# Moving the HGRN2 rounds one slot earlier and giving the branch's output normalisation its own slot before the attention ticks

A Trainium2 kernel in raw Bass, reviewed for correctness before it was run.

## The reference

~~~python
import math
import jax, jax.numpy as jnp
from jax import lax
import numpy as np
D_MODEL = 1024
BATCH = 1
SEQ = 512
DEPTH = 1
HEAD_DIM = 64
A_HEADS = 6
A_PATTERNS = ((128, 1), (512, 4), (2048, 16))
A_BLOCK = 128
B_HEADS = 4
B_KEY_DIM = 128
B_VAL_DIM = 64
B_CHUNK = 64
C_HEADS = 6
C_BLOCK = 256
C_TOPK = 3
C_QCHUNK = 32
N_BUCKETS = 32
MAX_DISTANCE = 2048
D_FF = 2816
CONV_WIDTH = 3
PLE_DIM = 256
EPS = 1e-6
NEG_BIG = -1e30
A_WIDTH = A_HEADS * HEAD_DIM
B_QK_WIDTH = B_HEADS * B_KEY_DIM
B_V_WIDTH = B_HEADS * B_VAL_DIM
C_WIDTH = C_HEADS * HEAD_DIM
MIX_WIDTH = A_WIDTH + B_V_WIDTH + C_WIDTH
IN_SPLIT_SIZES = (A_WIDTH, A_WIDTH, A_WIDTH, B_QK_WIDTH, B_QK_WIDTH, B_V_WIDTH, B_V_WIDTH, C_WIDTH, C_WIDTH, C_WIDTH)
IN_WIDTH = sum(IN_SPLIT_SIZES)
kernel_name = 'hybrid_dilated_hgrn2_moba_convffn'
def rms_norm(x, g):
    xf = x.astype(jnp.float32)
    y = xf * lax.rsqrt(jnp.mean(xf * xf, axis=-1, keepdims=True) + EPS)
    return (y * g.astype(jnp.float32)).astype(x.dtype)
def rel_bucket(dist):
    max_exact = N_BUCKETS // 2
    d = jnp.maximum(dist, 0)
    df = jnp.maximum(d, max_exact).astype(jnp.float32)
    large = max_exact + (jnp.log(df / max_exact) / math.log(MAX_DISTANCE / max_exact)
                         * (N_BUCKETS - max_exact)).astype(jnp.int32)
    large = jnp.minimum(large, N_BUCKETS - 1)
    return jnp.where(d < max_exact, d, large)
def dilated_branch(q, k, v, bias_table, window, dilation):
    Bsz, T, H, E = q.shape
    span = dilation * A_BLOCK
    Tp = -(-T // span) * span
    nb = Tp // span
    def to_blocks(a):
        a = jnp.pad(a, ((0, 0), (0, Tp - T), (0, 0), (0, 0)))
        a = a.reshape(Bsz, Tp // dilation, dilation, H, E).transpose(0, 2, 1, 3, 4)
        return a.reshape(Bsz, dilation, nb, A_BLOCK, H, E)
    def with_prev(a):
        prev = jnp.pad(a[:, :, :-1], ((0, 0), (0, 0), (1, 0), (0, 0), (0, 0), (0, 0)))
        return jnp.concatenate([prev, a], axis=3)
    qs = to_blocks(q)
    kk = with_prev(to_blocks(k))
    vv = with_prev(to_blocks(v))
    max_step = window // dilation
    qi = jnp.arange(A_BLOCK)[:, None]
    kj = jnp.arange(2 * A_BLOCK)[None, :]
    delta = qi + A_BLOCK - kj
    band = (delta >= 0) & (delta <= max_step)
    blk = jnp.arange(nb)[:, None, None]
    valid = band[None] & ((blk > 0) | (kj[None] >= A_BLOCK))
    bias = bias_table[:, rel_bucket(delta * dilation)]
    s = jnp.einsum('brnqhe,brnkhe->brnhqk', qs, kk) * (E ** -0.5) + bias
    s = jnp.where(valid[:, None], s, NEG_BIG)
    m = lax.stop_gradient(jnp.max(s, axis=-1, keepdims=True))
    pexp = jnp.exp(s - m)
    den = jnp.sum(pexp, axis=-1, keepdims=True)
    o = jnp.einsum('brnhqk,brnkhe->brnqhe', pexp / den, vv)
    lse = (m + jnp.log(den))[..., 0].transpose(0, 1, 2, 4, 3)
    def from_blocks(a):
        a = a.reshape((Bsz, dilation, nb * A_BLOCK) + a.shape[4:])
        a = jnp.swapaxes(a, 1, 2).reshape((Bsz, Tp) + a.shape[3:])
        return a[:, :T]
    return from_blocks(o), from_blocks(lse)
def dilated_attention(q, k, v, bias_table):
    outs, lses = [], []
    for window, dilation in A_PATTERNS:
        o, lse = dilated_branch(q, k, v, bias_table, window, dilation)
        outs.append(o)
        lses.append(lse)
    w = jax.nn.softmax(jnp.stack(lses, axis=0), axis=0)
    return jnp.einsum('gbth,gbthe->bthe', w, jnp.stack(outs, axis=0))
def hgrn2(q, z, i, g, lb, gnorm):
    Bsz, T, H, K = q.shape
    V = i.shape[-1]
    lb = lb.reshape(H, K)
    q = jax.nn.silu(q)
    sig = jax.nn.sigmoid(z)
    f = lb + (1.0 - lb) * sig
    log_f = jnp.log(jnp.maximum(f, 1e-30))
    kin = (1.0 - lb) * (1.0 - sig)
    Tp = -(-T // B_CHUNK) * B_CHUNK
    nc = Tp // B_CHUNK
    def chunks(a):
        a = jnp.pad(a, ((0, 0), (0, Tp - T), (0, 0), (0, 0)))
        return a.reshape(Bsz, nc, B_CHUNK, H, a.shape[-1]).transpose(1, 0, 3, 2, 4)
    causal = jnp.tril(jnp.ones((B_CHUNK, B_CHUNK), bool))[:, :, None]
    def step(S, xs):
        qc, kc, vc, gc = xs
        b = jnp.cumsum(gc, axis=2)
        diff = b[:, :, :, None, :] - b[:, :, None, :, :]
        decay = jnp.exp(jnp.where(causal, jnp.minimum(diff, 0.0), NEG_BIG))
        attn = jnp.einsum('bhik,bhjk,bhijk->bhij', qc, kc, decay)
        o = (jnp.einsum('bhij,bhjv->bhiv', attn, vc)
             + jnp.einsum('bhik,bhkv->bhiv', qc * jnp.exp(b), S))
        b_last = b[:, :, -1:, :]
        S = (jnp.exp(b_last[:, :, 0, :, None]) * S
             + jnp.einsum('bhjk,bhjv->bhkv', kc * jnp.exp(b_last - b), vc))
        return S, o
    S0 = jnp.zeros((Bsz, H, K, V), jnp.float32)
    _, o = lax.scan(step, S0, (chunks(q), chunks(kin), chunks(i), chunks(log_f)))
    o = o.transpose(1, 0, 3, 2, 4).reshape(Bsz, Tp, H, V)[:, :T]
    return rms_norm(o, gnorm) * jax.nn.silu(g)
def moba_attention(q, k, v, bias_table):
    Bsz, T, H, E = q.shape
    Tp = -(-T // C_BLOCK) * C_BLOCK
    nb = Tp // C_BLOCK
    topk = min(C_TOPK, nb)
    def heads_first(a):
        return jnp.pad(a, ((0, 0), (0, Tp - T), (0, 0), (0, 0))).transpose(0, 2, 1, 3)
    qh, kh, vh = heads_first(q), heads_first(k), heads_first(v)
    kb = kh.reshape(Bsz, H, nb, C_BLOCK, E)
    vb = vh.reshape(Bsz, H, nb, C_BLOCK, E)
    gate = jnp.einsum('bhte,bhne->bhtn', qh, jnp.mean(kb, axis=3))
    pos = jnp.arange(Tp)
    fully_past = jnp.arange(nb)[None, :] < (pos // C_BLOCK)[:, None]
    gate = jnp.where(fully_past, gate, NEG_BIG)
    gsel, idx = lax.top_k(gate, topk)
    sel_ok = gsel > 0.5 * NEG_BIG
    nq = Tp // C_QCHUNK
    def by_chunk(a):
        return a.reshape(Bsz, H, nq, C_QCHUNK, a.shape[-1]).transpose(2, 0, 1, 3, 4)
    bi = jnp.arange(Bsz)[:, None, None, None]
    hi = jnp.arange(H)[None, :, None, None]
    offs = jnp.arange(C_BLOCK)
    scale = E ** -0.5
    n_sel = topk * C_BLOCK
    def one_chunk(xs):
        qc, ic, okc, start = xs
        qpos = start + jnp.arange(C_QCHUNK)
        ksel = kb[bi, hi, ic]
        vsel = vb[bi, hi, ic]
        kpos = ic[..., None] * C_BLOCK + offs
        s_sel = (jnp.einsum('bhqe,bhqnle->bhqnl', qc, ksel) * scale
                 + bias_table[hi[..., None], rel_bucket(qpos[:, None, None] - kpos)])
        s_sel = jnp.where(okc[..., None], s_sel, NEG_BIG).reshape(Bsz, H, C_QCHUNK, n_sel)
        own = (start // C_BLOCK) * C_BLOCK
        kown = lax.dynamic_slice_in_dim(kh, own, C_BLOCK, axis=2)
        vown = lax.dynamic_slice_in_dim(vh, own, C_BLOCK, axis=2)
        rel = qpos[:, None] - (own + offs)[None, :]
        s_own = jnp.einsum('bhqe,bhle->bhql', qc, kown) * scale + bias_table[:, rel_bucket(rel)]
        s_own = jnp.where(rel >= 0, s_own, NEG_BIG)
        pr = jax.nn.softmax(jnp.concatenate([s_sel, s_own], axis=-1), axis=-1)
        return (jnp.einsum('bhqn,bhqne->bhqe', pr[..., :n_sel], vsel.reshape(Bsz, H, C_QCHUNK, n_sel, E))
                + jnp.einsum('bhql,bhle->bhqe', pr[..., n_sel:], vown))
    o = lax.map(one_chunk, (by_chunk(qh), by_chunk(idx), by_chunk(sel_ok), jnp.arange(nq) * C_QCHUNK))
    return o.transpose(1, 0, 3, 2, 4).reshape(Bsz, Tp, H, E)[:, :T]
def causal_dwconv(u, w, b):
    C = u.shape[-1]
    y = lax.conv_general_dilated(u, w[:, None, :].astype(u.dtype), window_strides=(1,),
                                 padding=((CONV_WIDTH - 1, 0),),
                                 dimension_numbers=('NWC', 'WIO', 'NWC'),
                                 feature_group_count=C)
    return y + b.astype(u.dtype)
def setup_inputs(seed: int = 0) -> dict:
    key = jax.random.key(seed)
    ks = jax.random.split(key, 17)
    f32 = jnp.float32
    def nrm(k, shape, scale):
        return jax.random.normal(k, shape, f32) * scale
    def gain(k, shape):
        return 1.0 + 0.02 * jax.random.normal(k, shape, f32)
    return {
        'x': nrm(ks[0], (BATCH, SEQ, D_MODEL), 1.0),
        'p': nrm(ks[1], (DEPTH, BATCH, SEQ, PLE_DIM), 1.0),
        'rel_bias': nrm(ks[2], (A_HEADS + C_HEADS, N_BUCKETS), 0.5),
        'norm_mix': gain(ks[3], (DEPTH, D_MODEL)),
        'w_in': nrm(ks[4], (DEPTH, D_MODEL, IN_WIDTH), D_MODEL ** -0.5),
        'w_out': nrm(ks[5], (DEPTH, MIX_WIDTH, D_MODEL), MIX_WIDTH ** -0.5),
        'lower_bounds': nrm(ks[6], (DEPTH, B_QK_WIDTH), 0.1),
        'hgrn_gnorm': gain(ks[7], (DEPTH, B_VAL_DIM)),
        'norm_ffn': gain(ks[8], (DEPTH, D_MODEL)),
        'w_up': nrm(ks[9], (DEPTH, D_MODEL, 2 * D_FF), D_MODEL ** -0.5),
        'conv_w': nrm(ks[10], (DEPTH, CONV_WIDTH, 2 * D_FF), CONV_WIDTH ** -0.5),
        'conv_b': nrm(ks[11], (DEPTH, 2 * D_FF), 0.01),
        'w_down': nrm(ks[12], (DEPTH, D_FF, D_MODEL), D_FF ** -0.5),
        'norm_ple': gain(ks[13], (DEPTH, D_MODEL)),
        'w_pe': nrm(ks[14], (DEPTH, PLE_DIM, D_MODEL), PLE_DIM ** -0.5),
        'w_pg': nrm(ks[15], (DEPTH, D_MODEL, D_MODEL), D_MODEL ** -0.5),
        'norm_final': gain(ks[16], (D_MODEL,)),
    }
def reference(x, p, rel_bias, norm_mix, w_in, w_out, lower_bounds, hgrn_gnorm, norm_ffn,
              w_up, conv_w, conv_b, w_down, norm_ple, w_pe, w_pg, norm_final):
    Bsz, T, _ = x.shape
    f32 = jnp.float32
    lb_sm = jax.nn.softmax(lower_bounds.astype(f32), axis=0)
    lb_all = jnp.cumsum(lb_sm, axis=0) - lb_sm[0]
    bias_a = rel_bias[:A_HEADS].astype(f32)
    bias_c = rel_bias[A_HEADS:].astype(f32)
    split_at = [int(s) for s in np.cumsum(IN_SPLIT_SIZES)[:-1]]
    for i in range(DEPTH):
        h = rms_norm(x, norm_mix[i])
        proj = (h @ w_in[i]).astype(f32)
        qa, ka, va, qb, fb, ib, gb, qc, kc, vc = jnp.split(proj, split_at, axis=-1)
        ya = dilated_attention(qa.reshape(Bsz, T, A_HEADS, HEAD_DIM), ka.reshape(Bsz, T, A_HEADS, HEAD_DIM),
                               va.reshape(Bsz, T, A_HEADS, HEAD_DIM), bias_a)
        yb = hgrn2(qb.reshape(Bsz, T, B_HEADS, B_KEY_DIM), fb.reshape(Bsz, T, B_HEADS, B_KEY_DIM),
                   ib.reshape(Bsz, T, B_HEADS, B_VAL_DIM), gb.reshape(Bsz, T, B_HEADS, B_VAL_DIM),
                   lb_all[i], hgrn_gnorm[i].astype(f32))
        yc = moba_attention(qc.reshape(Bsz, T, C_HEADS, HEAD_DIM), kc.reshape(Bsz, T, C_HEADS, HEAD_DIM),
                            vc.reshape(Bsz, T, C_HEADS, HEAD_DIM), bias_c)
        mix = jnp.concatenate([ya.reshape(Bsz, T, A_WIDTH), yb.reshape(Bsz, T, B_V_WIDTH),
                               yc.reshape(Bsz, T, C_WIDTH)], axis=-1).astype(x.dtype)
        x = x + mix @ w_out[i]
        h = rms_norm(x, norm_ffn[i])
        u = causal_dwconv(h @ w_up[i], conv_w[i], conv_b[i])
        ug, uv = jnp.split(u, 2, axis=-1)
        x = x + (jax.nn.silu(ug) * uv) @ w_down[i]
        gate = jax.nn.sigmoid(rms_norm(x, norm_ple[i]) @ w_pg[i])
        x = x + gate * (p[i].astype(x.dtype) @ w_pe[i])
    return rms_norm(x, norm_final)
_drawn_inputs = setup_inputs
def setup_inputs(seed=0):
    import zlib
    import numpy as np
    out = dict(_drawn_inputs(seed))
    spreads = {}
    factors = {'norm_mix': 6.067,
     'hgrn_gnorm': 8.0,
     'norm_ffn': 15.294,
     'conv_b': 29.46,
     'norm_ple': 200.0,
     'norm_final': 23.335,
     'w_pg': 22.928,
     'p': 8.0,
     'w_pe': 8.0}
    for name, (base, spread) in spreads.items():
        noise = np.random.default_rng([zlib.crc32(name.encode()), seed]).standard_normal(out[name].shape)
        drawn = base * np.exp(spread * noise) if base else spread * noise
        out[name] = __import__('jax').numpy.asarray(drawn.astype(out[name].dtype))
    for name, factor in factors.items():
        out[name] = (out[name] * factor).astype(out[name].dtype)
    return out
~~~

## The kernel before

This version passed the check below.

Parts that the change does not touch are left out, as marked.

~~~python
from contextlib import ExitStack
import numpy as np
import concourse.bass as bass
from concourse import mybir
ALU = mybir.AluOpType
ACT = mybir.ActivationFunctionType
F32 = mybir.dt.float32
F32R = mybir.dt.float32r
I32 = mybir.dt.int32
P = 128
SEQ = 512
D = 1024
KT = D // P
TT = SEQ // P
HEAD = 64
FF = 2816
FT = FF // P
PLE = 256
EPS = 1e-6
N_BUCKETS = 32
MAX_DISTANCE = 2048
HEADS = 12
PAIRS = HEADS // 2
B_HEADS = 4
LEVELS = 9
MASKED_LEVELS = 6
HALF_LEVEL = 7
TABLE = SEQ + P
LOG_FLOOR = float(np.log(1e-30))
SCALE = HEAD ** -0.5
NEG_BIG = -1e30
A_Q, A_K, A_V, B_Q, B_Z, B_I, B_G, C_Q, C_K, C_V = 0, 3, 6, 9, 13, 17, 19, 21, 24, 27
UNITS = []
GROUPS = []
def _unit(matrix, k0, nk, c0, nc=P):
    UNITS.append((matrix, k0, nk, c0, nc))
def _group(kind, index):
    GROUPS.append((kind, index, len(UNITS) - 1))
for _h in range(B_HEADS):
    _unit("w_in", 0, KT, (B_Z + _h) * P)
    _group("z", _h)
for _h in range(B_HEADS):
    _unit("w_in", 0, KT, (B_Q + _h) * P)
    _group("bq", _h)
# ... lines 45 to 54 left out
PROJ = len(UNITS)
for _f in range(KT):
    _unit("w_out", 0, KT, _f * P)
    _group("x", KT + _f)
UP = len(UNITS)
for _j in range(FT):
    _unit("w_up", 0, KT, _j * P)
    _group("gate", _j)
    _unit("w_up", 0, KT, FF + _j * P)
    _group("value", _j)
DOWN = len(UNITS)
for _f in range(KT):
    for _k0 in range(0, FT, KT):
        _unit("w_down", _k0, min(KT, FT - _k0), _f * P)
    _group("x", 2 * KT + _f)
PE_UNITS = len(UNITS)
for _c in range(2):
    _unit("w_pe", 0, PLE // P, _c * 512, 512)
PG = len(UNITS)
for _f in range(KT):
    _unit("w_pg", 0, KT, _f * P)
    _group("ple", _f)
N_UNITS = len(UNITS)
UP_PEELED, UP_ROUND = 8, 6
UP_PAIRS = UP_ROUND // 2
UP_ROUNDS = (2 * FT - UP_PEELED) // UP_ROUND
assert UP_PEELED + UP_ROUNDS * UP_ROUND == 2 * FT
RAW = 3
SPLIT = 3
TURN_LAG, VALUE_LAG = 4, 5
PROBS = 5
TURNED = 5
V_UNITS = [g[2] for g in GROUPS if g[0] == "v"]
ROUND_SLOT, ROUND_SLOTS = 9, 9
ROUNDS = 2 * (LEVELS + 1)
def rounds_in(slot):
    return [n for n in range(ROUNDS) if ROUND_SLOT + n * ROUND_SLOTS // ROUNDS == slot]
def fills_of(n):
    return [n] if n // 2 < LEVELS else [2 * n - 2 * LEVELS, 2 * n - 2 * LEVELS + 1]
def kept_after(fill):
    return fill + 1 + min(max(fill - 2 * HALF_LEVEL + 1, 0), 2)
FILLS = 2 * LEVELS + 4
B_OUT_SLOT = ROUND_SLOT + ROUND_SLOTS
STEPS = HEADS * TT
TICKS = STEPS + TURN_LAG
TICK_SLOTS = range(B_OUT_SLOT + 1, B_OUT_SLOT + 1 + TICKS // TT)
def tick_places(slot):
    return {PROJ - 1: (4, 5, 6, 7), PROJ: (1, 3, 4, 6), PROJ + 1: (0, 1, 2, 3)}.get(slot, (1, 3, 5, 7))
LAST_VALUES = 4
def values_place(slot):
    return 2
def ticks_in(slot):
    return [TT * TICK_SLOTS.index(slot) + i for i in range(TT)] if slot in TICK_SLOTS else []
def ticks_before_values(slot):
    here = sum(k <= values_place(slot) for k in tick_places(slot)) if slot in TICK_SLOTS else 0
    return TT * sum(s < slot for s in TICK_SLOTS) + here
def split_late(slot):
    return TICK_SLOTS[0] < slot < PROJ - 1
def head_of(n):
    return 2 * (n // (2 * TT)) + n % 2
def tile_of(n):
    return TT - 1 - n % (2 * TT) // 2
def rel_bucket(d):
    exact = N_BUCKETS // 2
    d = max(d, 0)
    if d < exact:
        return d
    return min(N_BUCKETS - 1, exact + int(np.log(d / exact) / np.log(MAX_DISTANCE / exact) * (N_BUCKETS - exact)))
def shape_constants():
    square = np.concatenate([np.eye(P), np.ones((P, P)), np.kron(np.eye(2), np.ones((HEAD, HEAD))), np.eye(P)[::-1]], 1)
    onehot = np.zeros((N_BUCKETS, TABLE))
    extra = np.full((HEADS, TABLE), NEG_BIG)
    for j in range(TABLE):
        d = SEQ - 1 - j
        onehot[rel_bucket(d), j] = 1
        if d >= 0:
            seen = (d <= 128) + (d % 4 == 0) + (d % 16 == 0)
# ... lines 132 to 145 left out
def build(nc, a, out):
    bias_dram = nc.dram_tensor("bias_table", [HEADS, TABLE], F32, kind="Internal").ap()
    with ExitStack() as ctx:
        def sb(name, shape, dt=F32, stack=ctx):
            return stack.enter_context(nc.sbuf_tensor(name, shape, dt))
        def sem(name):
            return ctx.enter_context(nc.semaphore(name))
# ... lines 153 to 181 left out
        b_kin, b_q = b_kq[:, 0, :, :], b_kq[:, 1, :, :]
        b_att = sb("b_att", [P, B_HEADS, 10 * P], F32, hgrn)
        b_chunk = sb("b_chunk", [P, 2, 2 * TT, HEAD], F32, hgrn)
        b_v = sb("b_v", [P, 2, TT, P], F32, hgrn)
# ... lines 186 to 222 left out
        banks = [ctx.enter_context(nc.psum_tensor(f"bank{i}", [P, 512], F32)) for i in range(8)]
        acc, score, turned, outs = banks[0:2], banks[2:4], banks[4:6], banks[6:8]
        PE_BANK = (2, 3, 6, 7)
        HALF_BANKS = ((banks[3], banks[7]), (banks[4], banks[5]))
# ... lines 227 to 241 left out
        squares_summed, root_chain, root_ready = sem("squares_summed"), sem("root_chain"), sem("root_ready")
        v_turned, v_ready = sem("v_turned"), sem("v_ready")
        z_chain, kin_arg, log_f, g_ready, kin_ready = (sem(s) for s in ("z_chain", "kin_arg", "log_f", "g_ready", "kin_ready"))
        f_ready, tot_ready, corner_zero, k_lo_blank = (sem(s) for s in ("f_ready", "tot_ready", "corner_zero", "k_lo_blank"))
        gate_ready, bq_ready = sem("gate_ready"), sem("bq_ready")
        qk_ready, b_spread = sem("qk_ready"), sem("b_spread")
        b_scored, b_kept, b_out, b_squared = (sem(s) for s in ("b_scored", "b_kept", "b_out", "b_squared"))
# ... lines 249 to 267 left out
        GROUP_OF = {g[2]: i for i, g in enumerate(GROUPS)}
        GROUP_AT = {(g[0], g[1]): i for i, g in enumerate(GROUPS)}
        def wait_taken(eng, group, rnd=0):
# ... lines 271 to 273 left out
            else:
                eng.wait_ge(acc_taken, rnd * UP_ROUND + sum(g[0] != "x" for g in GROUPS[:group + 1]))
        def tot_at(level):
            return 1024 - (2048 >> level)
# ... lines 278 to 283 left out
        ATT_AT = {(b, b): b for b in range(TT)}
        ATT_AT.update({(0, 1): 4, (2, 3): 5, (0, 2): 6, (0, 3): 7, (1, 2): 8, (1, 3): 9})
        def values_before_tick(m):
            return sum(ticks_before_values(u + 1) <= m for u in V_UNITS)
        w_dram = {name: a[name][0] for name in ("w_in", "w_out", "w_up", "w_down", "w_pe", "w_pg")}
        @block.sync
# ... lines 290 to 322 left out
                if u == PG + RAW:
                    sp.wait_ge(unit_done, PE_UNITS)
                    sp.dma_start(gain_row[:, :], a["norm_final"].rearrange("(o d) -> o d", o=1).to_broadcast([P, D]))\
                      .then_inc(gain_in, 16)
            for t, done, count in ((0, y_dve, 1), (1, y_act, 1), (2, y_dve, 2), (3, y_act, 2)):
                sp.wait_ge(done, count)
                sp.dma_start(out[0, t * P:(t + 1) * P, :], y_rows[:, t, :]).then_inc(stored, 16)
            sp.wait_ge(stored, 16 * TT)
        @block.tensor
        def _(pe):
            def products(bank, slot, k, nc_cols, c, x_hi, x_lo, first, last):
                at = k * nc_cols + c
                hi, lo = w_hi[:, slot, at:at + P], w_lo[:, slot, at:at + P]
                pe.matmul(bank, hi, x_hi, start=first, stop=False)
                pe.matmul(bank, hi, x_lo, start=False, stop=False)
                return pe.matmul(bank, lo, x_hi, start=False, stop=last)
            def wait_h(stage, k):
                pe.wait_ge(h_lo_ready, stage * KT + k + 1)
            def begin_unit(u, group, rnd=0):
                pe.wait_ge(wlo_ready, rnd * UP_ROUND + (u + 1))
                if group >= 2:
                    wait_taken(pe, group - 2, rnd)
            def sum_squares(stage):
                pe.wait_ge(sumsq_ready, KT * stage)
                pe.matmul(turned[0][:, :], ones, sumsq[:, :], start=True, stop=True).then_inc(squares_summed, 1)
            def spread_row():
                pe.wait_ge(diag_ready, 1)
                pe.matmul(turned[1][:, :], ones, scratch[:, 0, :], start=True, stop=True).then_inc(row_spread, 1)
            def b_round(n):
                level, pair = n // 2, n % 2
                if n < 2:
                    pe.wait_ge(bq_ready, B_HEADS)
                    pe.wait_ge(kin_ready, B_HEADS)
                else:
                    pe.wait_ge(qk_ready, n - 1)
                fills = fills_of(n)
                keys, queries = b_kin[:, pair, :], b_q[:, pair, :]
                if fills[-1] >= 2:
                    pe.wait_ge(b_kept, kept_after(fills[-1] - 2))
                bank = score[fills[0] % 2]
                if level <= MASKED_LEVELS:
                    for c in range(2 * TT):
                        for half in range(2):
                            at = (2 * c + half) * HEAD
                            mm = pe.matmul(bank[half * HEAD:(half + 1) * HEAD, c * HEAD:(c + 1) * HEAD],
                                           keys[:, at:at + HEAD], queries[:, at:at + HEAD], start=True, stop=True)
                elif level == HALF_LEVEL:
                    for b in range(TT):
                        for hh in range(2):
                            at = hh * SEQ + b * P
                            mm = pe.matmul(bank[hh * HEAD:(hh + 1) * HEAD, b * HEAD:(b + 1) * HEAD],
                                           keys[:, at:at + HEAD], queries[:, at + HEAD:at + P], start=True, stop=True)
                elif level == HALF_LEVEL + 1:
                    for c in range(TT):
                        at = 2 * c * P
                        mm = pe.matmul(bank[:, c * P:(c + 1) * P], keys[:, at:at + P], queries[:, at + P:at + 2 * P],
                                       start=True, stop=True)
                else:
                    for hh, fill in enumerate(fills):
                        at = hh * SEQ
                        for jb in range(2):
                            mm = pe.matmul(score[fill % 2][:, 2 * jb * P:2 * (jb + 1) * P],
                                           keys[:, at + jb * P:at + (jb + 1) * P], queries[:, at + 2 * P:at + 4 * P],
                                           start=True, stop=True)
                        if hh == 0:
                            mm.then_inc(b_scored, 1)
                mm.then_inc(b_scored, 1)
            def b_values(pair):
                pe.wait_ge(b_kept, kept_after(FILLS - 1))
                pe.wait_ge(b_spread, 4)
                pe.wait_ge(corner_zero, 1)
                pe.wait_ge(v_ready, pair + 1)
                for ib in range(TT):
                    for jb in range(ib + 1):
                        at = ATT_AT[jb, ib] * P
                        for hh in range(2):
                            rows = slice(hh * HEAD, (hh + 1) * HEAD)
                            mm = pe.matmul(outs[pair][rows, ib * P:(ib + 1) * P], b_v[:, pair, jb, rows],
                                           b_att[:, 2 * pair + hh, at:at + P], start=(jb == 0), stop=(jb == ib))
                mm.then_inc(b_out, 1)
            def b_norm_sum(pair):
                pe.wait_ge(b_squared, pair + 1)
                pe.wait_ge(v_ready, sum(u + 1 <= B_OUT_SLOT for u in V_UNITS))
                pe.matmul(turned[1 - pair][:, :], half_ones, b_f[:, pair, SEQ:2 * SEQ], start=True, stop=True)\
                  .then_inc(b_summed, 1)
            def turn_values(unit):
                g = V_UNITS.index(unit)
                wait_taken(pe, GROUP_OF[unit])
                steps_turned = ticks_before_values(unit + 1) - TURN_LAG
                if steps_turned > 0:
                    pe.wait_ge(probs_t_ready, min(steps_turned, STEPS))
                if g:
                    pe.wait_ge(v_ready, g)
                for t in range(TT):
                    mm = pe.transpose(turned[0][:, t * P:(t + 1) * P], v_t[:, t * P:(t + 1) * P], ident)
                mm.then_inc(v_turned, 1)
            def step_score(n):
                head, i = head_of(n), tile_of(n)
                pair = head // 2
                if n % (2 * TT) == 0:
                    pe.wait_ge(q_ready, 2 * (pair + 1))
                    pe.wait_ge(k_ready, 4 * (pair + 1))
                if n >= 2:
                    pe.wait_ge(logits, n - 1)
                if n == 0:
                    pe.wait_ge(k_lo_blank, 2)
                keys, hh, queries = (i + 1) * P, head % 2, slice(i * P, (i + 1) * P)
                pe.matmul(score[n % 2][:, 0:keys], q_both[:, pair % 3, hh, queries], k_both[:, pair % 3, hh, 0:keys],
                          start=True, stop=False)
                pe.matmul(score[n % 2][:, 0:keys], q_both[:, pair % 3, hh, queries], k_lo[:, pair % 3, hh, 0:keys],
                          start=False, stop=True).then_inc(scored, 1)
            def step_turn(n):
                pe.wait_ge(normed, n + 1)
                if n >= 2:
# ... lines 437 to 439 left out
                if n % 2 == 0:
                    pe.wait_ge(v_ready, values_before_tick(n + TURN_LAG))
                for b in range(tile_of(n) + 1):
                    mm = pe.transpose(turned[n % 2][:, b * P:(b + 1) * P], probs[:, n % PROBS, b * P:(b + 1) * P], flip)
                mm.then_inc(probs_turned, 1)
            def values_of_four(n):
                pair = n // (2 * TT)
                pe.wait_ge(probs_t_ready, n + 4)
                if n % (2 * TT) == 0:
                    pe.wait_ge(v_ready, 2 + pair + 1)
                    if pair < 2:
                        pe.wait_ge(b_normed, pair + 1)
                    else:
                        pe.wait_ge(mix_ready, pair - 1)
                for step in (n, n + 2):
                    i = tile_of(step)
                    for jb in range(i + 1):
                        for hh in range(2):
                            rows = slice(hh * HEAD, (hh + 1) * HEAD)
                            mm = pe.matmul(outs[pair % 2][rows, i * P:(i + 1) * P], v_tok[:, pair % 3, jb, rows],
                                           probs_t[:, (step + hh) % TURNED, jb * P:(jb + 1) * P], start=(jb == 0), stop=(jb == i))
                mm.then_inc(weighted, 1)
            def tick(m):
                if 0 <= m - TURN_LAG < STEPS:
                    step_turn(m - TURN_LAG)
                if m >= VALUE_LAG and (m - VALUE_LAG) % 4 == 3:
                    values_of_four(m - VALUE_LAG - 3)
                if m < STEPS:
                    step_score(m)
            def mixers(slot, k):
                for at, n in zip((1, 4, 6), rounds_in(slot)):
                    if k == at:
                        b_round(n)
                if slot == B_OUT_SLOT:
                    if k == 1:
                        b_values(0)
                    if k == 4:
                        b_values(1)
                if slot == B_OUT_SLOT + 1 and k == 2:
                    b_norm_sum(0)
                if slot == B_OUT_SLOT + 1 and k == 4:
                    b_norm_sum(1)
                for at, m in zip(tick_places(slot), ticks_in(slot)):
                    if k == at:
                        tick(m)
                if slot == TICK_SLOTS[-1] and k == LAST_VALUES:
                    values_of_four(STEPS - 4)
                if slot - 1 in V_UNITS and k == values_place(slot):
                    turn_values(slot - 1)
            pe.wait_ge(ident_in, 16)
            for t in range(TT):
                pe.wait_ge(x_in[t], 16)
                if t >= 2:
                    pe.wait_ge(x_kept_dve, t - 1)
                    pe.wait_ge(x_kept_act, t - 1)
                for f in range(KT):
                    bank = banks[(2, 3, 6, 7)[t % 2 * 2 + f // 4]]
                    mm = pe.transpose(bank[:, f % 4 * P:(f % 4 + 1) * P], x_rows[:, t, f * P:(f + 1) * P], ident)
                    if f % 4 == 3:
                        mm.then_inc(x_turned, 1)
                if t == 2:
                    pe.wait_ge(vec_in, 16 * 5)
                    pe.transpose(banks[4][:, 0:4 * KT + 1], vec_rows[:, :], ident[0:4 * KT + 1, 0:4 * KT + 1])\
                      .then_inc(vec_turned, 1)
            def turn_conv():
                pe.wait_ge(conv_in, 16 * 2)
                pe.wait_ge(vec_ready, 1)
                for c in range(4):
                    mm = pe.transpose(banks[4][:, c * 2 * FT:(c + 1) * 2 * FT], conv_rows[:, c, :], ident[0:2 * FT, 0:2 * FT])
                mm.then_inc(conv_turned, 1)
            def look_up_bias():
                pe.wait_ge(table_in, 16 * 3)
# ... lines 512 to 514 left out
            for u in range(PROJ):
                begin_unit(u, GROUP_OF[u])
                for k in range(KT):
                    if u == 0:
                        wait_h(0, k)
                    if u == 1 and k == 5:
                        pe.wait_ge(square_in, 16)
                        spread_row()
                    if u == 2 and k == 5:
                        turn_conv()
                    if u == 3 and k == 5:
                        look_up_bias()
                    mm = products(acc[u % 2][:, :], u % SPLIT, k, P, 0, h_hi[:, k, :], h_lo[:, k, :], k == 0, k == KT - 1)
# ... lines 528 to 535 left out
            for u in range(PROJ, UP):
                early = u < PROJ + 2
                begin_unit(u, GROUP_OF[u])
                for k in range(KT - 1 if early else KT):
                    if u == PROJ and k == 3:
                        pe.wait_ge(b_mixed, 2)
                    elif u == PROJ and k < 7:
                        pe.wait_ge(mix_ready, k + 1 if k < 3 else k - 1)
                    mm = products(acc[u % 2][:, :], u % SPLIT, k, P, 0, *mixed(k), k == 0, k == KT - 1)
# ... lines 545 to 606 left out
            for f in range(KT - 1):
                u, group = PG + f, GROUP_AT["ple", f]
                begin_unit(u, group)
                for k in range(KT):
                    if f == 0:
                        wait_h(2, k)
                    if f and k == 6:
                        turn_result(f - 1)
                    mm = products(acc[group % 2][:, :], u % SPLIT, k, P, 0, h_hi[:, k, :], h_lo[:, k, :], k == 0, k == KT - 1)
# ... lines 616 to 624 left out
            for h in range(2):
# ... lines 626 to 628 left out
                for k in range(KT):
                    mm = products(acc[(group + h) % 2][:, half], u % SPLIT, k, P, 0, h_hi[:, k, half], h_lo[:, k, half],
                                  k == 0, k == KT - 1)
                    if h and k == 2:
                        turn_result(KT - 2)
                    if h and k == 6:
                        pe.wait_ge(y_squared, TT * (KT - 3))
                        turn_half(0)
# ... lines 637 to 639 left out
        def _(act):
# ... lines 641 to 677 left out
            def take(group, rnd=0):
# ... lines 679 to 697 left out
                elif kind == "bq":
                    wait_taken(act, group)
                    part = b_q[:, i // 2, (i % 2) * SEQ:(i % 2 + 1) * SEQ]
                    act.activation(part, part, ACT.Silu).then_inc(bq_ready, 1)
                elif kind in ("gate", "value"):
                    c = i if kind == "gate" else FT + i
# ... lines 704 to 733 left out
            def key_of(h):
                act.wait_ge(kin_arg, h + 1)
                part = b_kin[:, h // 2, (h % 2) * SEQ:(h % 2 + 1) * SEQ]
                act.activation(part, part, ACT.Exp, scale=-1.0).then_inc(kin_ready, 1)
            def forget_of(h):
                act.wait_ge(g_ready, h + 1)
# ... lines 740 to 748 left out
            def b_square(pair):
                act.wait_ge(b_out, pair + 1)
                act.activation(b_f[:, pair, SEQ:2 * SEQ], outs[pair][:, :], ACT.Square).then_inc(b_squared, 1)
            def b_rstd_of(pair):
                v, r = b_tot[:, pair, 0:SEQ], b_tot[:, pair, SEQ:2 * SEQ]
                act.wait_ge(b_summed, pair + 1)
# ... lines 755 to 773 left out
                act.wait_ge(logits, n + 1)
                act.activation(probs[:, n % PROBS, 0:keys], probs[:, n % PROBS, 0:keys], ACT.Exp, scale=-1.0,
                               bias=row_min[:, n:n + 1], accum_out=row_sum[:, n:n + 1]).then_inc(exped, 1)
            def step_keep(n):
                keys = (tile_of(n) + 1) * P
                act.wait_ge(probs_turned, n + 1)
                if n >= TURNED:
                    act.wait_ge(weighted, (n - TURNED) // 4 + 1)
                act.activation(probs_t[:, n % TURNED, 0:keys], turned[n % 2][:, 0:keys], ACT.Copy).then_inc(probs_t_ready, 1)
            def bias_of(pair):
                return bass.AP(tensor=bias_dram.tensor, offset=2 * pair * TABLE, ap=[[1, P], [TABLE, 2], [1, SEQ]])
            def mixers(slot):
                for i, n in enumerate(rounds_in(slot)):
                    split_piece(slot, i)
                    if n // 2 == HALF_LEVEL:
                        spread_chunks(n % 2)
                if slot == B_OUT_SLOT:
                    act.wait_ge(b_kept, kept_after(FILLS - 1))
                    act.wait_ge(table_out, 16)
                    load_bias(0)
                    load_bias(1)
                    b_square(0)
                    b_square(1)
                for i, m in enumerate(ticks_in(slot)):
                    if m % (2 * TT) == 0 and 2 * TT <= m < (PAIRS - 1) * 2 * TT:
                        act.wait_ge(logits, m)
                        load_bias(m // (2 * TT) + 1)
                    if 0 <= m - TURN_LAG < STEPS:
                        step_keep(m - TURN_LAG)
                    if m < STEPS:
                        step_exp(m)
                    if slot == B_OUT_SLOT + 1 and i in (1, 2):
                        b_rstd_of(i - 1)
                    if slot < PROJ - 1:
                        split_piece(slot, i)
                if ROUND_SLOT <= slot < PROJ - 1:
                    for n in range(len(rounds_in(slot) or ticks_in(slot)), 2):
                        split_piece(slot, n)
            def square_rows(t):
                act.wait_ge(x_in[t], 16)
                if t:
                    act.wait_ge(rows_squared, t)
                act.activation(scratch[:, 2:4, :].rearrange("p a n -> p (a n)"), x_rows[:, t, :], ACT.Square,
                               accum_out=stat[:, 0, t:t + 1]).then_inc(rows_squared, 1)
            for t in range(TT):
                if t < 3:
                    square_rows(t)
                else:
                    act.wait_ge(vec_turned, 1)
                    act.activation(vec_cols[:, :], banks[4][:, 0:4 * KT + 1], ACT.Copy, scale=-0.5).then_inc(vec_ready, 1)
                    split_hi(0)
                act.wait_ge(x_turned, 2 * t + 2)
                act.activation(x_t[:, 4:8, t * P:(t + 1) * P],
                               banks[(3, 7)[t % 2]][:, :].rearrange("p (f c) -> p f c", f=4), ACT.Copy).then_inc(x_kept_act, 1)
            act.wait_ge(x_kept_act, TT)
            act.wait_ge(x_kept_dve, TT)
            act.wait_ge(vec_ready, 1)
            for f in range(KT):
                gain_x(0, f)
            square_rows(3)
            split_hi(1)
            act.wait_ge(filled, 1)
            def beside_unit(u):
                beside = u == PROJ + 1
                kind = GROUPS[GROUP_OF[u - 1]][0] if u - 1 in GROUP_OF else None
                if beside:
                    mixers(u)
                if kind == "x":
                    take(GROUP_OF[u - 1])
                if u == UP + 1:
                    root(1)
                    act.preload_act_table(ACT.Silu)
                if u == PROJ - 1:
                    for n in range(2):
                        split_piece(u, n)
                if u + 2 < N_UNITS:
                    split_hi(u + 2)
                if u == PE_UNITS:
                    act.preload_act_table_set("natural_log_exp_and_others")
                if u == 1:
                    spread()
                if u == PE_UNITS + 1:
                    root(2)
                    act.preload_act_table(ACT.Sigmoid)
                if 2 <= u < 2 + B_HEADS:
                    key_of(u - 2)
                    forget_of(u - 2)
                if kind not in (None, "x"):
                    take(GROUP_OF[u - 1])
                if u == ROUND_SLOT + 1:
                    act.preload_act_table_set("natural_log_exp_and_others")
                if u == 3:
                    act.wait_ge(conv_turned, 1)
                    act.activation(conv_cols[:, :, :], banks[4][:, 0:8 * FT].rearrange("p (c b) -> p c b", c=4),
                                   ACT.Copy).then_inc(conv_ready, 1)
                if u == 6:
                    act.wait_ge(table_ready, 2)
                    act.dma_start(bias_dram, table[:, :]).then_inc(table_out, 16)
                if u <= PROJ and not beside:
                    mixers(u)
                if u == DOWN + 10:
                    act.wait_ge(p_turned, 1)
                    for c in range(2):
                        act.activation(p_hi[:, c, :], turned[c][:, :], ACT.Copy).then_inc(p_hi_ready, 1)
                if PE_UNITS <= u < PG:
                    for c in range(4):
                        f = 4 * (u - PE_UNITS) + c
                        if c < 3:
                            act.wait_ge(pe_done, 3 * (u - PE_UNITS) + c + 1)
                        else:
                            act.wait_ge(unit_done, u + 1)
                        act.activation(pe_out[:, f, :], banks[PE_BANK[f % 4]][:, :], ACT.Copy).then_inc(pe_kept, 1)
                if PG + 1 < u < N_UNITS - 1:
                    square_result(u - 2 - PG)
            for u in range(UP + UP_PEELED):
                beside_unit(u)
            with act.Fori(0, UP_ROUNDS, 1) as rnd:
                for u in range(UP + UP_PEELED, UP + UP_PEELED + UP_ROUND):
                    split_hi(u + 2, rnd)
                    take(GROUP_OF[u - 1], rnd)
            for u in range(DOWN, N_UNITS):
# ... lines 895 to 925 left out
        def _(dve):
# ... lines 927 to 1040 left out
            def split_piece(slot, hh):
                kind, i, _ = GROUPS[GROUP_OF[slot - 1]]
                own, other = (slice(h * HEAD, (h + 1) * HEAD) for h in (hh, 1 - hh))
                if kind == "q" and 0 <= hh < 2:
                    dve.wait_ge(q_hi_ready, 2 * i + hh + 1)
                    dve.tensor_tensor(q_both[other, i % 3, hh, :], scratch[own, 0, :],
                                      q_both[own, i % 3, hh, :].bitcast(F32), ALU.subtract).then_inc(q_ready, 1)
                elif kind == "k" and 0 <= hh < 2:
                    dve.wait_ge(k_hi_ready, 2 * i + hh + 1)
                    dve.tensor_copy(k_both[other, i % 3, hh, :], k_both[own, i % 3, hh, :].bitcast(F32)).then_inc(k_ready, 1)
# ... lines 1051 to 1072 left out
            def decayed(n):
                level, pair = n // 2, n % 2
                dve.wait_ge(b_scored, n - 1)
                if level == 1:
                    dve.wait_ge(f_ready, B_HEADS)
                    ins = dve.tensor_tensor(b_q[:, pair, :], b_q[:, pair, :], b_f[:, pair, :], ALU.mult)
                else:
# ... lines 1080 to 1090 left out
            def keep_scores(n):
                level, pair = n // 2, n % 2
                for hh, fill in enumerate(fills_of(n)):
# ... lines 1094 to 1117 left out
                    ins.then_inc(b_kept, 1)
            def b_norm(pair):
                v, r, c = b_tot[:, pair, 0:SEQ], b_tot[:, pair, SEQ:2 * SEQ], b_f[:, pair, 0:SEQ]
                dve.wait_ge(b_rstd, pair + 1)
# ... lines 1122 to 1139 left out
            def keep_values(unit):
                g = V_UNITS.index(unit)
                dve.wait_ge(v_turned, g + 1)
                if g >= 5:
                    dve.wait_ge(weighted, 2 * (g - 4))
                to = b_v[:, g, :, :] if g < 2 else v_tok[:, (g - 2) % 3, :, :]
                dve.tensor_copy(to, turned[0][:, :].rearrange("p (t c) -> p t c", t=TT)).then_inc(v_ready, 1)
            def step_logits(n):
                head, i = head_of(n), tile_of(n)
# ... lines 1149 to 1158 left out
                dve.wait_ge(exped, n + 1)
                dve.reciprocal(row_inv[:, n:n + 1], row_sum[:, n:n + 1]).then_inc(inverted, 1)
            def keep_mixed(pair):
                dve.wait_ge(weighted, 2 * (pair + 1))
                dve.tensor_copy(mix_a_hi[:, pair, :], outs[pair % 2][:, :]).then_inc(mix_hi_ready, 1)
                dve.wait_ge(mix_hi_ready, pair + 1)
                dve.tensor_tensor(mix_a_lo[:, pair, :], outs[pair % 2][:, :], mix_a_hi[:, pair, :].bitcast(F32), ALU.subtract)\
                   .then_inc(mix_ready, 1)
            def mixers(slot):
                for i, n in enumerate(rounds_in(slot)):
                    if 2 <= n + 1 < ROUNDS:
                        decayed(n + 1)
                    keep_scores(n)
                    split_piece(slot, i - 1)
                first = ticks_in(slot)[0] if slot in TICK_SLOTS else 0
                values_at = ticks_before_values(slot) - first if slot - 1 in V_UNITS else None
                if values_at == 0 or (values_at is not None and slot not in TICK_SLOTS):
                    keep_values(slot - 1)
                for i, m in enumerate(ticks_in(slot)):
                    if m < STEPS:
                        step_logits(m)
                    if 0 < m <= STEPS:
                        step_invert(m - 1)
                    if i == 0 and split_late(slot):
                        split_lo(slot + 2)
                    if values_at == i + 1:
                        keep_values(slot - 1)
                    if m - VALUE_LAG >= 0 and (m - VALUE_LAG) % (2 * TT) == 2 * TT - 1:
                        keep_mixed((m - VALUE_LAG) // (2 * TT))
                    if slot < PROJ - 1:
                        split_piece(slot, i - 1)
                    if (slot - B_OUT_SLOT, i) in ((1, 3), (2, 1)):
                        b_norm(slot - B_OUT_SLOT - 1)
                    if (slot - B_OUT_SLOT, i) in ((3, 3), (4, 3)):
                        b_mix(slot - B_OUT_SLOT - 3)
                if slot == TICK_SLOTS[-1]:
                    keep_mixed(PAIRS - 1)
                if ROUND_SLOT <= slot < PROJ - 1:
                    for hh in range(max(len(rounds_in(slot) or ticks_in(slot)) - 1, 0), 2):
                        split_piece(slot, hh)
            for t in range(TT):
                dve.wait_ge(x_turned, 2 * t + 1)
                dve.tensor_copy(x_t[:, 0:4, t * P:(t + 1) * P], banks[(2, 6)[t % 2]][:, :].rearrange("p (f c) -> p f c", f=4))\
                   .then_inc(x_kept_dve, 1)
            split_lo(0)
            dve.wait_ge(x_kept_dve, TT)
            dve.wait_ge(x_kept_act, TT)
            for f in range(KT):
                lo_x(0, f)
            split_lo(1)
            rstd_of_rows()
            dve.wait_ge(ident_in, 16)
            diagonal()
            def finish_table():
                dve.wait_ge(table_in, 16 * 3)
                dve.wait_ge(table_sum, 1)
                dve.scalar_tensor_tensor(out=table[:, 0:512], in0=outs[0][0:HEADS, :], scalar=-1.0, in1=extra[:, 0:512],
                                         op0=ALU.mult, op1=ALU.subtract).then_inc(table_ready, 1)
                dve.scalar_tensor_tensor(out=table[:, 512:TABLE], in0=outs[1][0:HEADS, 0:TABLE - 512], scalar=-1.0,
                                         in1=extra[:, 512:TABLE], op0=ALU.mult, op1=ALU.subtract).then_inc(table_ready, 1)
            def beside_unit(u):
                beside = u == PROJ + 1
                kind = GROUPS[GROUP_OF[u - 1]][0] if u - 1 in GROUP_OF else None
                if beside:
                    mixers(u)
                if u == UP + 1:
                    root_step(1)
                if u - 1 in GROUP_OF:
                    take(GROUP_OF[u - 1])
                if u == PROJ - 1:
                    for hh in range(2):
                        split_piece(u, hh)
                if u + 2 < N_UNITS and not split_late(u):
                    split_lo(u + 2)
                if kind:
                    use(GROUP_OF[u - 1])
                if u == 4:
                    finish_table()
                if UP + 2 < u <= DOWN + 1 and (u - UP) % 2 == 1:
                    split_act((u - UP) // 2 - 1)
                if u <= PROJ and not beside:
                    mixers(u)
                if u == DOWN + 10:
# ... lines 1242 to 1316 left out
        def _(pool):
# ... lines 1318 to 1329 left out
            for level in range(1, LEVELS - 1):
# ... lines 1331 to 1333 left out
                if level == 1:
                    pool.wait_ge(f_ready, B_HEADS)
                else:
                    pool.wait_ge(tot_ready, level - 1)
# ... lines 1338 to 1362 left out
_INS = ["x", "p", "rel_bias", "norm_mix", "w_in", "w_out", "hgrn_gnorm", "norm_ffn", "w_up", "conv_w", "conv_b",
        "w_down", "norm_ple", "w_pe", "w_pg", "norm_final"]
def kernel(**inputs):
# ... lines 1366 to 1370 left out
    aps = {name[3:]: nc.dram_tensor(name, v.shape, mybir.dt.from_np(v.dtype), kind="ExternalInput").ap()
           for name, v in arrays.items()}
    out = nc.dram_tensor("out", (1, SEQ, D), F32, kind="ExternalOutput").ap()
# ... lines 1374 to 1376 left out
~~~

## The change

The HGRN2 score rounds start one projection slot sooner, at slot 8, with each head pair waiting only for its own queries and keys. The attention ticks stay in slots 19 to 31. This frees slot 18 for the HGRN2 norm sums, reciprocal roots and normalisation, which used to share slots 19 and 20 with the first attention ticks. The aim is to lift that work out of the crowded tick slots and shorten the critical path.

~~~diff
--- before.py
+++ after.py
@@ -84,9 +84,9 @@
 TURN_LAG, VALUE_LAG = 4, 5
 PROBS = 5
 TURNED = 5
 V_UNITS = [g[2] for g in GROUPS if g[0] == "v"]
-ROUND_SLOT, ROUND_SLOTS = 9, 9
+ROUND_SLOT, ROUND_SLOTS = 8, 9
 ROUNDS = 2 * (LEVELS + 1)
 def rounds_in(slot):
     return [n for n in range(ROUNDS) if ROUND_SLOT + n * ROUND_SLOTS // ROUNDS == slot]
 def fills_of(n):
@@ -96,9 +96,9 @@
 FILLS = 2 * LEVELS + 4
 B_OUT_SLOT = ROUND_SLOT + ROUND_SLOTS
 STEPS = HEADS * TT
 TICKS = STEPS + TURN_LAG
-TICK_SLOTS = range(B_OUT_SLOT + 1, B_OUT_SLOT + 1 + TICKS // TT)
+TICK_SLOTS = range(B_OUT_SLOT + 2, B_OUT_SLOT + 2 + TICKS // TT)
 def tick_places(slot):
     return {PROJ - 1: (4, 5, 6, 7), PROJ: (1, 3, 4, 6), PROJ + 1: (0, 1, 2, 3)}.get(slot, (1, 3, 5, 7))
 LAST_VALUES = 4
 def values_place(slot):
@@ -350,10 +350,10 @@
                 pe.matmul(turned[1][:, :], ones, scratch[:, 0, :], start=True, stop=True).then_inc(row_spread, 1)
             def b_round(n):
                 level, pair = n // 2, n % 2
                 if n < 2:
-                    pe.wait_ge(bq_ready, B_HEADS)
-                    pe.wait_ge(kin_ready, B_HEADS)
+                    pe.wait_ge(bq_ready, 2 * (n + 1))
+                    pe.wait_ge(kin_ready, 2 * (n + 1))
                 else:
                     pe.wait_ge(qk_ready, n - 1)
                 fills = fills_of(n)
                 keys, queries = b_kin[:, pair, :], b_q[:, pair, :]
@@ -401,9 +401,9 @@
                                            b_att[:, 2 * pair + hh, at:at + P], start=(jb == 0), stop=(jb == ib))
                 mm.then_inc(b_out, 1)
             def b_norm_sum(pair):
                 pe.wait_ge(b_squared, pair + 1)
-                pe.wait_ge(v_ready, sum(u + 1 <= B_OUT_SLOT for u in V_UNITS))
+                pe.wait_ge(v_ready, sum(u <= B_OUT_SLOT for u in V_UNITS))
                 pe.matmul(turned[1 - pair][:, :], half_ones, b_f[:, pair, SEQ:2 * SEQ], start=True, stop=True)\
                   .then_inc(b_summed, 1)
             def turn_values(unit):
                 g = V_UNITS.index(unit)
@@ -476,9 +476,9 @@
                     if k == 4:
                         b_values(1)
                 if slot == B_OUT_SLOT + 1 and k == 2:
                     b_norm_sum(0)
-                if slot == B_OUT_SLOT + 1 and k == 4:
+                if slot == B_OUT_SLOT + 1 and k == 5:
                     b_norm_sum(1)
                 for at, m in zip(tick_places(slot), ticks_in(slot)):
                     if k == at:
                         tick(m)
@@ -801,15 +801,16 @@
                     if 0 <= m - TURN_LAG < STEPS:
                         step_keep(m - TURN_LAG)
                     if m < STEPS:
                         step_exp(m)
-                    if slot == B_OUT_SLOT + 1 and i in (1, 2):
-                        b_rstd_of(i - 1)
                     if slot < PROJ - 1:
                         split_piece(slot, i)
                 if ROUND_SLOT <= slot < PROJ - 1:
                     for n in range(len(rounds_in(slot) or ticks_in(slot)), 2):
                         split_piece(slot, n)
+                if slot == B_OUT_SLOT + 1:
+                    b_rstd_of(0)
+                    b_rstd_of(1)
             def square_rows(t):
                 act.wait_ge(x_in[t], 16)
                 if t:
                     act.wait_ge(rows_squared, t)
@@ -859,9 +860,9 @@
                     key_of(u - 2)
                     forget_of(u - 2)
                 if kind not in (None, "x"):
                     take(GROUP_OF[u - 1])
-                if u == ROUND_SLOT + 1:
+                if u == ROUND_SLOT + 2:
                     act.preload_act_table_set("natural_log_exp_and_others")
                 if u == 3:
                     act.wait_ge(conv_turned, 1)
                     act.activation(conv_cols[:, :, :], banks[4][:, 0:8 * FT].rearrange("p (c b) -> p c b", c=4),
@@ -1186,17 +1187,18 @@
                     if m - VALUE_LAG >= 0 and (m - VALUE_LAG) % (2 * TT) == 2 * TT - 1:
                         keep_mixed((m - VALUE_LAG) // (2 * TT))
                     if slot < PROJ - 1:
                         split_piece(slot, i - 1)
-                    if (slot - B_OUT_SLOT, i) in ((1, 3), (2, 1)):
-                        b_norm(slot - B_OUT_SLOT - 1)
                     if (slot - B_OUT_SLOT, i) in ((3, 3), (4, 3)):
                         b_mix(slot - B_OUT_SLOT - 3)
                 if slot == TICK_SLOTS[-1]:
                     keep_mixed(PAIRS - 1)
                 if ROUND_SLOT <= slot < PROJ - 1:
                     for hh in range(max(len(rounds_in(slot) or ticks_in(slot)) - 1, 0), 2):
                         split_piece(slot, hh)
+                if slot == B_OUT_SLOT + 1:
+                    b_norm(0)
+                    b_norm(1)
             for t in range(TT):
                 dve.wait_ge(x_turned, 2 * t + 1)
                 dve.tensor_copy(x_t[:, 0:4, t * P:(t + 1) * P], banks[(2, 6)[t % 2]][:, :].rearrange("p (f c) -> p f c", f=4))\
                    .then_inc(x_kept_dve, 1)
~~~

## The check

The check is the build for the chip, then a run in the instruction-level simulator with its race detector on. The run must end, and the outputs must be finite and agree with the reference within bounds. The ways it can end:

A. it passes
B. a data race: two accesses to the same memory (SBUF, PSUM or DRAM) that nothing orders, a PSUM bank conflict among them
C. a semaphore race: a wait that different increments can meet, or an increment or clear that is not ordered with a wait and can change what the wait sees
D. deadlock or hang: instructions wait on each other for ever, whether the build finds the cycle, the simulator stops, or the run times out
E. NaN or inf turns up in an output or on the way
F. wrong values: finite, but they differ from the reference by more than the check allows
G. a read of memory that was never written or still holds another tile's data, or an access out of bounds
H. the build refuses the kernel: no space, an operand or instruction that the hardware rules do not allow, or a check of the builder such as low-precision accumulation
I. the chip stops the program with an error

## The review, before the run

**Slot arithmetic.** The input projection is 30 columns of 128, so `PROJ` is 30. Before, rounds filled slots 9–17, `B_OUT_SLOT` was 18 and ticks ran in 19–31. Now rounds fill 8–16, `B_OUT_SLOT` is 17, slot 18 holds the norms, and `TICK_SLOTS` is still 19–31. Tick order and the q/k/v ring distances are unchanged.

**Early start of the rounds.** Slot 8 holds rounds 0, 1 and 2.
- Round 0 waits for `bq_ready` and `kin_ready` at 2, round 1 for 4. Only ACT increments either, in head order, and heads 0–1 are pair 0, so the counts fit.
- The fourth Silu is ACT's `take` of unit 7 in slot 8. DVE's `take` of that unit precedes DVE's `mixers(8)`, and neither needs later PE work.
- `decayed(2)` is ordered through `b_scored` behind a PE round that waited for pair 0. `decayed(3)` is likewise ordered for pair 1.
- `split_piece` at slot 8 sees kind `bq`, which the visible DVE branches ignore.

**Activation table.** The preload stays at u = 10 (`ROUND_SLOT + 2`). Safe.

**ACT and DVE moves.** `b_rstd_of` and `b_norm` for both pairs now run at the end of slot 18, before any tick. On DVE, `keep_values` precedes `b_norm`. `b_mix` moves to slots 20 and 21, still after `b_norm`. The order within each engine is sound.

**Bank `turned[0]` and `v_ready` in slot 18.** This place deserves the least trust. `b_norm_sum(1)` writes `turned[0]`, which `turn_values` also fills and DVE's `keep_values` drains. The guard in `b_norm_sum` is now `sum(u <= B_OUT_SLOT for u in V_UNITS)`, meaning every V unit up to 17.

The unit list is partly elided, but the rest pins it down. Eight z/bq units leave 22: two B_I, two B_G, and six pairs of q, k, v.
- Unit 29 must be a v, because slot 30 performs no q/k split.
- Unit 28 must be a q or k, since slot 29 splits early and delays its ticks to k = 4–7.
- Period three backwards from 29 gives v at 26, 23, 20, 17 and 14, with both B_I units before them.

Unit 17 is therefore very likely in `V_UNITS`, and the guard is 4. The edit itself fits this: without a V at 17, the old and new formulas give the same number.

Unit 17 is turned in slot 18 at `values_place`, which is k = 2. `b_norm_sum(0)` also runs in slot 18 at `k == 2`. In PE's `mixers` the line `b_norm_sum(0)` stands above `turn_values(slot - 1)`. PE's in-order stream is then:
1. `b_norm_sum(0)`: wait `v_ready >= 4`. Only units before 17 are kept, so the value is 3.
2. `turn_values(17)`: transposes, then `v_turned` becomes 4.

The fourth `v_ready` comes only from DVE's `keep_values(17)`, which waits for `v_turned >= 4`. PE waits for DVE, and DVE waits for an increment behind PE's own wait. ACT then blocks in `b_rstd_of(0)` on `b_summed`.

In the old layout the same count was harmless. Unit 17 was turned in slot 18 and the norm sums came in slot 19. Moving `b_norm_sum(1)` to k = 5 puts pair 1 after the turn, but pair 0 carries the same wait at k = 2. Pair 0 writes `turned[1]` and does not need that V unit at all.

**Other checks.** `b_values` at slot 17 needs the first two V units, which are turned earlier. `b_square` still waits for `b_out`. `step_turn` reuses `turned` only from slot 20, later relative to the norm sums than before. Arithmetic and shapes are unchanged.

The remaining doubt is the elided unit order. If unit 17 were not a V, no other fault stands out.

A 0.15, B 0.04, C 0.01, D 0.76, E 0.01, F 0.01, G 0.01, H 0.01, I 0.00

Forecast: D

## The result

The version deadlocked.

~~~text
DeadlockException: Deadlock detected!
simulate(): machine quiescent with 36 timeline(s) still parked — deadlock:
  core 0 I-110: parked on SemWait { wait: SyncWait { sync_type: semaphore, id: 104, ant_name: Some("wlo_ready"), wait_mode: sem_ge_imm, wait_value: Some(22), wait_reg: None }, receive_overhead_ns: 0 }
  core 0 I-1198: parked on DeviceAcquire { device: Engine { engine: PE, component: WAIT_STAGE }, role: OTHER, parts: DeviceParts { mask: 65535, mode: 0 } }
  core 0 I-1198: parked on SemWait { wait: SyncWait { sync_type: semaphore, id: 142, ant_name: Some("v_ready"), wait_mode: sem_ge_imm, wait_value: Some(4), wait_reg: None }, receive_overhead_ns: 29 }
  core 0 I-1200: parked on DeviceAcquire { device: Engine { engine: PE, component: WAIT_STAGE }, role: OTHER, parts: DeviceParts { mask: 65535, mode: 0 } }
  core 0 I-3827: parked on SemWait { wait: SyncWait { sync_type: semaphore, id: 160, ant_name: Some("b_summed"), wait_mode: sem_ge_imm, wait_value: Some(1), wait_reg: None }, receive_overhead_ns: 8 }
  core 0 I-3829: parked on DeviceAcquire { device: Engine { engine: Activation, component: WAIT_STAGE }, role: OTHER, parts: DeviceParts { mask: 65535, mode: 0 } }
  core 0 I-3831: parked on DeviceAcquire { device: Engine { engine: Activation, component: WAIT_STAGE }, role: OTHER, parts: DeviceParts { mask: 65535, mode: 0 } }
  core 0 I-3833: parked on DeviceAcquire { device: Engine { engine: Activation, component: WAIT_STAGE }, role: OTHER, parts: DeviceParts { mask: 65535, mode: 0 } }
  core 0 I-3835: parked on DeviceAcquire { device: Engine { engine: Activation, component: WAIT_STAGE }, role: OTHER, parts: DeviceParts { mask: 65535, mode: 0 } }
  core 0 I-3837: parked on DeviceAcquire { device: Engine { engine: Activation, component: WAIT_STAGE }, role: OTHER, parts: DeviceParts { mask: 65535, mode: 0 } }
  core 0 I-3839: parked on DeviceAcquire { device: Engine { engine: Activation, component: WAIT_STAGE }, role: OTHER, parts: DeviceParts { mask: 65535, mode: 0 } }
  core 0 I-4967: parked on SemWait { wait: SyncWait { sync_type: semaphore, id: 141, ant_name: Some("v_turned"), wait_mode: sem_ge_imm, wait_value: Some(4), wait_reg: None }, receive_overhead_ns: 7 }
  core 0 I-4969: parked on DeviceAcquire { device: Engine { engine: DVE, component: WAIT_STAGE }, role: OTHER, parts: DeviceParts { mask: 65535, mode: 0 } }
  core 0 I-4971: parked on DeviceAcquire { device: Engine { engine: DVE, component: WAIT_STAGE }, role: OTHER, parts: DeviceParts { mask: 65535, mode: 0 } }
[cut]
~~~

## The repair

A later version passed the same check. Against the failing version:

~~~diff
--- before.py
+++ after.py
@@ -396,19 +396,19 @@
                     for jb in range(ib + 1):
                         at = ATT_AT[jb, ib] * P
                         for hh in range(2):
                             rows = slice(hh * HEAD, (hh + 1) * HEAD)
                             mm = pe.matmul(outs[pair][rows, ib * P:(ib + 1) * P], b_v[:, pair, jb, rows],
                                            b_att[:, 2 * pair + hh, at:at + P], start=(jb == 0), stop=(jb == ib))
                 mm.then_inc(b_out, 1)
             def b_norm_sum(pair):
                 pe.wait_ge(b_squared, pair + 1)
-                pe.wait_ge(v_ready, sum(u <= B_OUT_SLOT for u in V_UNITS))
+                pe.wait_ge(v_ready, sum(u + 1 <= B_OUT_SLOT + pair for u in V_UNITS))
                 pe.matmul(turned[1 - pair][:, :], half_ones, b_f[:, pair, SEQ:2 * SEQ], start=True, stop=True)\
                   .then_inc(b_summed, 1)
             def turn_values(unit):
                 g = V_UNITS.index(unit)
                 wait_taken(pe, GROUP_OF[unit])
                 steps_turned = ticks_before_values(unit + 1) - TURN_LAG
                 if steps_turned > 0:
                     pe.wait_ge(probs_t_ready, min(steps_turned, STEPS))
                 if g:
~~~

## Why

**The fault.** It is one wait in `b_norm_sum`: `pe.wait_ge(v_ready, sum(u <= B_OUT_SLOT for u in V_UNITS))`. The change lowered `B_OUT_SLOT` from 18 to 17 and rewrote the condition from `u + 1 <= B_OUT_SLOT` to `u <= B_OUT_SLOT`. Both forms count the V units up to 17, and the parked PE wait shows that this count is 4. The sums themselves moved from slot 19 to slot 18, while V unit 17 is still turned in slot 18.

**Code order on PE in slot 18.** Two pieces of work are keyed to `k == 2`.
1. `b_norm_sum(0)` stands higher in PE's `mixers`. It waits for `v_ready >= 4`.
2. `turn_values(slot - 1)`, here unit 17, is the last statement of `mixers`, with `values_place` returning 2. Its last transpose increments `v_turned` to 4.

**Code order on DVE in slot 18.** `mixers` calls `keep_values(17)`, which has g = 3. It waits for `v_turned >= 4` and then increments `v_ready` to 4.

PE waits for DVE's fourth `v_ready`. DVE waits for a fourth `v_turned`, which lies behind PE's own wait in PE's program order. This is a cycle.

**The tool's lines.** They match term by term.
- I-1198 is parked on `v_ready` for 4, beside PE's wait stage.
- I-4967 is parked on `v_turned` for 4, with DVE entries queued after it.
- I-3827 is parked on `b_summed` for 1. This is ACT in `b_rstd_of(0)`, whose increment is attached to PE's stuck matmul.
- `wlo_ready` for 22 is a consequence. DVE's last visible split before `mixers(18)` is `split_lo(20)`, the 21st. The printout does not name that waiter's engine.

The printout also settles that unit 17 is the fourth V unit. Were the fourth V unit earlier, its turn would fall in slot 17 or before, and `v_turned` would already be 4.

**Why the earlier version passed.** Unit 17 was turned in slot 18 and the sums came in slot 19, so the wait for 4 lay after the turn.

**The repair.** The new condition is `u + 1 <= B_OUT_SLOT + pair`.
- Pair 0 counts units up to 16, giving 3. Those were turned by slot 17, so the wait can be met.
- Pair 1 counts units up to 17, giving 4. It runs at `k == 5`, after the turn at `k == 2`, and DVE's `keep_values(17)` comes before `b_norm` on DVE.

This cures the fault. Pair 0 writes `turned[1 - pair]`, that is `turned[1]`, while the V turn and its copy use `turned[0]`, so no needed ordering is lost. Pair 1 writes `turned[0]` and keeps the full wait. Moving `b_norm_sum(0)` to a place after `k == 2` would also break the cycle (not run).

**Lines with no part in the fault.** The repair leaves alone the `bq_ready` and `kin_ready` waits, `TICK_SLOTS`, the moved `b_rstd_of` and `b_norm`, the table preload and the `k == 5` place, and it passes with them.

**Not settled.** The list of 36 timelines is cut after 14, and the exact V units other than 17 are not printed. No speed is shown for either version.

## On a chip

Yes, it would hang there too (not run): the PE stream as coded holds the transposes that DVE needs behind the wait that DVE must satisfy. The Trainium skill, "Debugging Trainium Hangs", lists an unsatisfiable set of semaphore waits as a usual cause of kernel hangs, and "TensorE: Matmul & The Clock Gate" says matmuls, of which a transpose is one, stay in program order.

## The review in hindsight

The forecast was right, and the waits it named are among those the tool printed: `v_ready` for 4 on PE and `v_turned` for 4 on DVE, which form the cycle, and `b_summed` for 1 on ACT, which hangs behind it.

The deciding step was placing two actions that share `k == 2` in statement order: "In PE's `mixers` the line `b_norm_sum(0)` stands above `turn_values(slot - 1)`." The other half was evaluating the rewritten sum instead of accepting it as a re-indexing, which showed that the required count stayed at 4 while the slot moved one earlier.

The position of the V units was inferred from a period of three, because that part of the unit list is left out. The review marked it as "very likely", and the run confirms it for unit 17. The remark that pair 0 writes `turned[1]` and does not need that V unit also anticipated the repair. No real flaw stands out.

## What to carry to other kernels

When work moves to an earlier slot, re-evaluate each wait threshold in it as a number, and ask whether everything in the waiter's own stream that the increment reaching that number depends on still comes earlier in that stream. Where two actions share one trigger, such as the same `k`, the order of the statements decides which is issued first. Where a wait protects one bank, check whether each waiter uses that bank and what else the threshold guards: a user of another bank that carries the same threshold can close a cycle for nothing.
